# A change to a kernel

A Trainium2 kernel in raw Bass. Each change is traced through the code before it is run; then its result is given, and at the end why.

## The inputs

From the reference program:

~~~python
D_MODEL = 2048
BATCH = 1
SEQ = 256
DEPTH = 1
MIX_WIDTH = D_MODEL
HEAD_DIM = 128
ATTN_WIDTH = MIX_WIDTH // 2
ATTN_HEADS = ATTN_WIDTH // HEAD_DIM
POOL_WIDTH = MIX_WIDTH - ATTN_WIDTH
POOL_WINDOWS = (2, 4, 8, 16)
POOL_GROUPS = len(POOL_WINDOWS)
POOL_GROUP_WIDTH = POOL_WIDTH // POOL_GROUPS
IN_WIDTH = 3 * ATTN_WIDTH + POOL_WIDTH
MOBA_BLOCK = 256
MOBA_TOPK = 3
Q_CHUNK = 64
REL_BUCKETS = 32
REL_MAX_DIST = 1024
D_FF = 256 * ((8 * D_MODEL // 3 + 255) // 256)
CONV_WIDTH = 3
EPS = 1e-6
NEG = -1e30
DEPTH_2 = 2
N_META = 16
GRID_W = 64
EPS_2 = 1e-5
N_EVEN = (DEPTH_2 + 1) // 2
N_ODD = DEPTH_2 // 2
SSD_HEAD_DIM = 64
SSD_WIDTH = D_MODEL
SSD_HEADS = SSD_WIDTH // SSD_HEAD_DIM
SSD_GROUPS = 8
SSD_STATE = 128
SSD_GN = SSD_GROUPS * SSD_STATE
SSD_CONV = 5
SSD_CONV_CH = SSD_WIDTH + 2 * SSD_GN
CHUNK = 128
CONV_WIDTH_2 = D_MODEL
CONV_KERNEL = 31
IN_E = sum(IN_E_SIZES)
OUT_E = SSD_WIDTH + CONV_WIDTH_2
NA_HEAD_DIM = 64
NA_WIDTH = D_MODEL
NA_KH = 8
NA_KW = 16
def setup_inputs(seed=0):
    out = dict(first_inputs(seed))
    for name, value in second_inputs(seed + 1).items():
        if name != "x":
            out[name + "_2"] = value
    return out
def setup_inputs(seed=0):
    import zlib
    import numpy as np
    out = dict(_drawn_inputs(seed))
    spreads = {}
    factors = {'attn_norm_g': 3.832,
     'q_norm_g': 8.0,
     'k_norm_g': 8.0,
     'ffn_norm_g': 3.633,
     'conv_b': 7.642,
     'e_norm_g_2': 3.909,
     'e_conv_b_2': 3.938,
     'e_ssd_norm_g_2': 6.029,
     'e_dw_b_2': 8.0,
     'e_ln_g_2': 8.0,
     'e_ln_b_2': 8.0,
     'o_norm_g_2': 8.0,
     'o_rpb_2': 8.0,
     'final_norm_g_2': 22.183,
     'e_D_2': 64.0}
    for name, (base, spread) in spreads.items():
        noise = np.random.default_rng([zlib.crc32(name.encode()), seed]).standard_normal(out[name].shape)
        drawn = base * np.exp(spread * noise) if base else spread * noise
        out[name] = __import__('jax').numpy.asarray(drawn.astype(out[name].dtype))
    for name, factor in factors.items():
        out[name] = (out[name] * factor).astype(out[name].dtype)
    return out
~~~

## The kernel

This version passes the check below. Parts that the changes do not touch are left out, as marked.

~~~python
from contextlib import ExitStack
import concourse.bass as bass
import numpy as np
from concourse import mybir
P = 128
D = 2048
KT = D // P
META = 16
SEQ = 256
TOK = META + SEQ
HEADS = 8
FF = 5632
# ... lines 13 to 25 left out
NK, NR, NC, NS = 176, 88, 40, 44
# ... lines 27 to 34 left out
ADD, SUB, MUL, MAX = ALU.add, ALU.subtract, ALU.mult, ALU.max
PHASES = {
# ... lines 37 to 59 left out
SEGS = ((P, 0, 272), (P, 272, 144), (16, 416, 16))
FROM = ((0, P, 2 * P), (0, 0, 0))
BLOCKS = ((0, P, 2 * P), (TOK - P, TOK - 2 * P, 0))
DW = 432
class Slot:
    def __init__(self, phase, i, j, k, pair, add):
        self.phase, self.i, self.j, self.k, self.pair, self.add = phase, i, j, k, pair, add
    def at(self, per, extra):
        n = per * self.add + extra
        return self.pair * (2 * per) + n if not isinstance(self.pair, int) else 2 * per * self.pair + n
    def shifted(self, n):
        return Slot(self.phase, self.i, self.j + 12 * n, self.k + 6 * n, self.pair, self.add + n)
def slots(pair):
    return [Slot("ssd", pair, 12 * n, 6 * n, pair, n) for n in range(2)]
SLOT6, SLOT7 = Slot("ssd6", 0, 0, 0, 0, 6), Slot("ssd7", 0, 0, 0, 0, 7)
def program(nc, io):
    ctx = ExitStack()
    with ctx:
        base = 16512
        arena = [base]
        def at(name, cols, dtype=F32, offset=None):
            size = 2 if dtype == BF16 else 4
            shape, n = [P, cols], cols * size
            if offset is None:
                offset = arena[0]
                arena[0] += -(-n // 32) * 32
            return nc.alloc_sbuf_tensor_at(name, shape, dtype, offset=offset)
        raw = [at(f"raw{s}", CW) for s in range(RING)]
        whi = [at(f"whi{s}", CW, F32R) for s in range(RING)]
        wlo = [at(f"wlo{s}", CW, F32R) for s in range(RING)]
        x = at("x", KT * TOK)
        xhl = at("xhl", 2 * KT * XW, F32R)
        gaps = nc.alloc_sbuf_tensor_at("gaps", [P, KT * XW], F32, offset=arena[0] - 2 * KT * XW * 4)
        xh, xl = xhl[:, LINE:KT * XW], xhl[:, KT * XW + LINE:2 * KT * XW]
        LINES = 2 * LINE
        t2 = xhl[:, LINES:LINES + 2 * KT * SEQ]
        T0 = 3 * LINE
        th, tl = xhl[:, T0:T0 + KT * SEQ], xhl[:, T0 + KT * SEQ:T0 + 2 * KT * SEQ]
        Y = arena[0]
        arena[0] = Y + 2 * FT * SEQ * 4 + 256
        V0 = arena[0]
        vec = at("vec", NKEPT)
        ident = at("ident", P)
        ones = at("ones", P)
        tri = at("tri", 2 * DW, BF16)
        rs = [at("rs0", TOK)]
        S0 = arena[0]
        sq = at("sq", 2 * TOK)
        acc = at("acc", TOK)
        nv = at("nv", TOK)
        nt = at("nt", TOK)
        eps = at("eps", 2)
        U = arena[0]
        fhl = at("fhl", LINES + 2 * FT * SEQ, F32R, Y)
        f2 = fhl[:, LINES:LINES + 2 * FT * SEQ]
        ug = at("ug", SEQ + 2, F32, U)
        uv = at("uv", SEQ + 2, F32, U + 1056)
        cg = at("cg", SEQ, F32, S0)
        cv = at("cv", SEQ, F32, S0 + TOK * 4)
        a = Y + 32 * SEQ * 4 + LINES * 4
        b = a + 28288
        praw = at("praw", 8 * TOK, F32, a)
        pa = at("pa", 8 * TOK, F32, a + 8704)
        pb = at("pb", 6 * TOK, F32, a + 2 * 8704)
        poolw = [at("poolw0", 4 * SEQ, F32, a + 23936), at("poolw1", 4 * SEQ, F32, b + 24576)]
        corr = at("corr", 64, F32, a + 28032)
        btab = at("btab", HEADS * 384, F32, b)
        onehot = at("onehot", 384, F32, a + 8704)
        browt = at("browt", 384, F32, a + 2 * 8704)
        qk = at("qk", 512, F32, b + 12288)
        qkn = at("qkn", 512, F32, b + 14336)
        sqq = at("sqq", 512, F32, b + 16384)
        vq = at("vq", 512, F32, b + 18432)
        nq = at("nq", 512, F32, b + 20480)
        vt = at("vt", SEQ, F32, b + 22528)
        vr = at("vr", 2 * P, F32, b + 23552)
        xsq = [at(f"xsq{n}", 8 * TOK, F32, Y + n * 8704) for n in range(2)]
        sc = at("sc", 384, F32, U)
        pts = at("pts", 384, F32, S0)
        sm = at("sm", 8, F32, U + 1536)
        yah = at("yah", KT * TOK, F32R, Y)
        yal = at("yal", KT * TOK, F32R, Y + 17408)
        Y3 = Y + 34816 + KT * XW * 4
        zb = at("zb", KT * XW, F32, Y + 34816)
        uc = at("uc", KT * XW, F32, Y3)
        ybh = at("ybh", KT * XW, F32R, Y3)
        ybl = at("ybl", KT * XW, F32R, Y + 34816)
# ... lines 147 to 152 stand in the diff
        eb = [at(f"eb{n}", 2 * DW, F32, s0 + 28672 + n * 3456) for n in range(2)]
        xr = [at(f"xr{n}", 3 * SEQ, F32, s0 + 35584 + n * 3072) for n in range(2)]
        cbm = [at(f"cbm{n}", DW, F32, s0 + 41728 + n * 1728) for n in range(2)]
        ez = [at(f"ez{n}", TOK, F32, s0 + 45184 + n * 1088) for n in range(2)]
        dtx = at("dtx", TOK, F32, s0 + 47360)
        dta = at("dta", TOK, F32, s0 + 48448)
        dtb = at("dtb", TOK, F32, s0 + 49536)
        dtc = at("dtc", TOK, F32, s0 + 50624)
        pad5 = [at(f"pad5{n}", TOK + 4, F32, (s0 + 51712, s0 + 52832, s0 + 54016, V0 + -(-VECS["ffn_conv"][0] // 8) * 32)[n]) for n in range(4)]
        ea = at("ea", 8, F32, s0 + 53952)
        acs = at("acs", TOK, F32, U)
        dtr = at("dtr", 3 * 64, F32, U + 1088)
        acsr = at("acsr", 3 * 64, F32, U + 1088 + 768)
        za = [nv, nt]
        gt = at("gt", TOK, F32, w)
        vt2 = at("vt2", TOK, F32, w + 1088)
        zt = at("zt", TOK, F32, w + 2176)
        c31 = at("c31", TOK, F32, w + 3264)
        u31 = at("u31", TOK + 30, F32, w + 4352)
        lsum = at("lsum", TOK, F32, w + 5568)
        lacc = at("lacc", TOK, F32, w + 6656)
        ars = at("ars", TOK, F32, w + 7744)
        lt = [at(f"lt{n}", TOK, F32, w + 8832 + n * 1088) for n in range(2)]
        lsq = at("lsq", 2 * TOK, F32, w + 11008)
        ohl = at("ohl", LINES + 2 * KT * SEQ, F32R, Y)
        o2 = ohl[:, LINES:LINES + 2 * KT * SEQ]
        n0 = Y + 34816
        cmask = at("cmask", 4 * 2 * NC, F32, w + 13184)
        btr = at("btr", 2 * 192, F32, n0)
        btm = at("btm", 4 * NK, F32, n0 + 3072)
        qt = at("qt", SEQ, F32, n0 + 6144)
        kt_ = at("kt", 4 * 72, F32, n0 + 7168)
        nvt = at("nvt", 2 * NK, F32, n0 + 1536)
        nz = at("nz", SEQ, F32, n0 + 9344)
        nzs = at("nzs", SEQ, F32, n0 + 10368)
        nvr = at("nvr", 4 * P, F32, n0 + 11392)
        nsc = [at(f"nsc{n}", NK, F32, n0 + (13440, 14144, 36864, 37568)[n]) for n in range(4)]
        nps = [at(f"nps{n}", 2 * SEQ, F32, n0 + (15104, 38272)[n]) for n in range(2)]
        nst = at("nst", 12, F32, n0 + 18176)
        nez = at("nez", SEQ, F32, n0 + 18240)
        no = at("no", SEQ, F32, n0 + 19264)
        result = at("result", KT * SEQ, F32, n0 + 20480)
        brow = nc.dram_tensor("bias_row", (HEADS, 384), F32, kind="Internal").ap()
        brows = nc.dram_tensor("bias_rows", (P, HEADS * 384), F32, kind="Internal").ap()
        arows = nc.dram_tensor("decay_rows", (64, TOK), F32, kind="Internal").ap()
        nrows = nc.dram_tensor("rpb_rows", (2 * NPAIR, 7, 64 * P), F32, kind="Internal").ap()
        bank = [ctx.enter_context(nc.psum_tensor(f"bank{n}", [P, 512], F32)) for n in range(8)]
        tapped, peg, pez, psum_l = ([bank[3][:, 0:TOK], bank[4][:, 0:TOK]], bank[5][:, 0:TOK],
                                    bank[6][:, 0:TOK], bank[7][:, 0:TOK])
        pin_bank = [bank[n] for n in (0, 1, 7, 3, 4, 5, 0, 1)]
        four = (bank[1], bank[0], bank[4], bank[5])
        mean, lrs, squares = bank[3][:, 0:TOK], bank[7][:, 0:TOK], bank[7][:, 0:TOK]
        le = [bank[6][:, 0:TOK], bank[3][:, 0:TOK]]
        sems = {}
        def sem(name):
            if name not in sems:
                sems[name] = ctx.enter_context(nc.semaphore(name))
            return sems[name]
        for s_ in range(RING):
            sem(f"raw_in{s_}")
        def chunk(phase, i, j):
            return i * PHASES[phase][1] + (first(phase, 1) + j)
        def turn(phase, i, j):
            return i * (PHASES[phase][1] // RING) + (first(phase, 1) + j) // RING
        def tile(phase, i, k):
            return i * PHASES[phase][2] + (first(phase, 2) + k)
        def pbank(phase, k):
            return bank[(first(phase, 2) + k) % 2]
        def wait_chunk_done(eng, phase, i, j):
            eng.wait_ge(sem("chunk_done"), chunk(phase, i, j) + (1 + RING))
        def wait_lo(eng, phase, i, j):
            eng.wait_ge(sem("lo_done"), chunk(phase, i, j) + (1 + RING))
        class Chain:
            def __init__(self, eng, name):
                self.eng, self.sem, self.base = eng, sem(name), 0
                self.begin()
            def begin(self, i=0, per=0, start=0):
                self.i, self.per, self.start, self.k = i, per, start, 0
            def mark(self, ins):
                ins.then_inc(self.sem, 1)
# ... lines 233 to 257 left out
        def vcol(name, k=0, i=0, per=0, rows=P):
            o = VECS[name][0] + k
            if isinstance(i, int):
                return vec[0:rows, o + per * i:o + per * i + 1]
            return vec[0:rows, bass.ds(i * per + o, 1)]
        def ncol(t, k, i, per, rows=P):
            if isinstance(i, int):
                return t[0:rows, k + per * i:k + per * i + 1]
            return t[0:rows, bass.ds(i * per + k, 1)]
        ALL_FROM, ALL_TO = turn("xbc", 0, 0) + 1, turn("outb", 0, 0) + 1
        block = ctx.enter_context(nc.Block())
        def vslot(name, S, per, extra):
            return vcol(name, per * S.add + extra, S.pair, 2 * per)
        @block.sync
        def _(sp):
# ... lines 273 to 279 left out
            def stream(phase, weights, tiles, per_tile, width=CW, first_tile=0, between=()):
                n, chunks, _ = PHASES[phase]
# ... lines 282 to 328 left out
            for n, half in enumerate((1, 0)):
# ... lines 330 to 356 left out
            with sp.Fori(0, NPAIR) as i:
# ... lines 358 to 361 left out
                for h in range(2):
                    for r in range(4):
                        rows = nrows[bass.ds(i * 2 + h, 1), 3 - r:7 - r, 55:55 + 32 * (P - 1)]
                        rows = rows.rearrange("a r (c n) -> c (a r) n", n=P - 1)[:, :, 0:48]
                        sp.dma_start(btr[32 * r:32 * r + 32, 192 * h:192 * h + 192].rearrange(
                            "c (r n) -> c r n", r=4), rows).then_inc(sem("btr_in"), 16)
                for j in range(4, 8):
                    load("na", i, j, io["w_na"], 4, j // 2, (j % 2) * CW, CW)
            for n, (tile_, half) in enumerate(((0, 0), (1, 0), (2, 0), (0, 1), (1, 1), (2, 1), (3, 0), (3, 1))):
# ... lines 371 to 374 left out
            for n, (lo_, hi_) in enumerate(STORES):
# ... lines 376 to 380 left out
        def _(pool):
# ... lines 382 to 410 left out
            def mixed(g, src, shift):
                w_ = 2 << g
# ... lines 413 to 415 left out
                for n in (2 * g, 2 * g + 1):
                    mean_ = p3(src, n, n + 1, META, TOK, shift)
                    behind_chunk()
                    gch.mark(G.tensor_scalar(mean_, mean_, 1.0 / w_, None, MUL))
# ... lines 420 to 441 left out
            def clamp(g, k):
# ... lines 443 to 445 left out
                for h in range(2):
                    for n, (rows, o, w_) in enumerate(SEGS):
                        c, t0 = n * 64 + 4 * g + 2 * k + h, h * TOK + FROM[0][n]
                        ins = G.tensor_scalar(ef[k][0:rows, h * DW + o:h * DW + o + w_], bc[2 * k][0:rows, t0:t0 + w_],
                                              acsr[0:rows, c:c + 1], 0.0, SUB, ALU.min)
# ... lines 451 to 456 left out
            for n in range(2):
                for h in range(2):
                    G.memset(ef[n][:, h * DW + 416:h * DW + 432], 0.0)
                    G.memset(eb[n][:, h * DW + 416:h * DW + 432], 0.0)
# ... lines 461 to 503 left out
            for h in range(2):
                for b_ in range(2):
                    ins = G.memset(by_row(btm, (2 * h + b_) * NK, (0, NC)[b_], 4), 0.0)
            ins.then_inc(sem("meta_ready"), 1)
            pool.wait_ge(sem("meta_ready"), 1)
            with pool.Fori(0, NPAIR) as i:
                pool.wait_ge(sem("btr_in"), i * 128 + 128)
                pool.wait_ge(sem("btm_free"), i + 1)
                for h in range(2):
                    raw_ = btr[:, 192 * h:192 * h + 192].rearrange("p (r n) -> p r n", r=4)
                    for b_ in range(2):
                        m_ = cmask[:, 4 * NC * b_:4 * NC * (b_ + 1)].rearrange("p (r n) -> p r n", r=4)
                        from_ = raw_[:, :, (8, 0)[b_]:(8, 0)[b_] + NC]
                        ins = G.tensor_tensor(by_row(btm, (2 * h + b_) * NK, (4, 0)[b_], NC), from_, m_, ADD)
                    ins.then_inc(sem("btr_free"), 1)
        @block.scalar
        def _(act):
# ... lines 521 to 553 left out
            def residual(phase, ph):
                def body(i, last=False, begun=False):
                    for j in range(PHASES[phase][1]):
                        if not (last and j >= PHASES[phase][1] - LEAD) and not (begun and j == 0):
# ... lines 558 to 565 left out
                if phase == "naout":
                    with act.Fori(2, 7) as i:
                        body(i)
                    body(7, last=True)
# ... lines 570 to 682 left out
            def up(i, last=False):
# ... lines 684 to 700 left out
                if last:
# ... lines 702 to 708 left out
            up(43, last=True)
# ... lines 710 to 718 left out
            A.activation(ea[0:64, 0:1], vcol("a_log", rows=64), ACT.Exp)
# ... lines 720 to 726 left out
            def silu_x(S, q):
                act.wait_ge(sem("c5_ready"), S.at(4, 4 + q + 1))
                gate(cx[(S.add + 1) % 2][q][:, :], c5[q][:, :], ACT.Silu, "cx_ready")
            def relu(S, k):
# ... lines 731 to 733 left out
                for h in range(2):
                    for n, (rows, o, w_) in enumerate(SEGS):
                        t0 = h * TOK + FROM[1][n]
                        ins = A.activation(eb[k][0:rows, h * DW + o:h * DW + o + w_], bc[2 * k + 1][0:rows, t0:t0 + w_],
                                           ACT.Relu, scale=-1.0,
                                           bias=ncol(acsr, n * 64 + 32 + 2 * k + h + 4 * S.add, S.pair, 8, rows))
                ins.then_inc(sem("folded"), 1)
            def exps(S, v):
# ... lines 742 to 745 left out
                A.activation(e_[0:16, :, 416:DW], e_[0:16, :, 416:DW], ACT.Exp,
# ... lines 747 to 832 left out
            for n, S in enumerate(slots(0)):
# ... lines 834 to 936 left out
        def _(pe):
            T = nc.tensor
# ... lines 939 to 942 left out
            def product(phase, i, j, k, mh, ml, kts, width, off, n, start, stop, to=None, done=True):
# ... lines 944 to 948 left out
                for n_, kt in enumerate(kts):
                    r, o = kt % (4 if phase == "dt" else 8), kt * width + off
                    wh, wl = whi[s][:, r * P:r * P + P], wlo[s][:, r * P:r * P + P]
                    head, last = start and n_ == 0, stop and n_ == len(kts) - 1
# ... lines 953 to 955 left out
                    T.matmul(to_, wh, xh_, start=head, stop=False)
                    T.matmul(to_, wh, xl_, start=False, stop=False)
                    ins = T.matmul(to_, wl, xh_, start=False, stop=last)
                if done:
                    ins.then_inc(sem("chunk_done"), 1)
            def joined(phase, i, j, k, m2, kts, start, stop, to=None, done=True):
# ... lines 962 to 965 left out
                for n_, kt in enumerate(kts):
                    r, o = kt % 8, 2 * kt * SEQ
                    wh, wl = whi[s][:, r * P:r * P + P], wlo[s][:, r * P:r * P + P]
                    head, last = start and n_ == 0, stop and n_ == len(kts) - 1
                    both_, high_ = by_lines(m2[:, o:o + 2 * SEQ]), by_lines(m2[:, o:o + SEQ])
                    T.matmul(by_lines(pb_[:, :]), wh, both_, start=head, stop=False)
                    ins = T.matmul(by_lines(pb_[:, 0:SEQ]), wl, high_, start=False, stop=last)
# ... lines 973 to 982 left out
            def norm(n, cols=TOK):
                T.matmul(bank[2][:, 0:cols], ones[:, :], acc[:, 0:cols], start=True,
# ... lines 985 to 989 left out
            for kt in range(8):
                pe.wait_ge(sem("xs_ready"), kt + 1)
                if kt < 2:
                    wh, wl = whi[0][:, kt * P:kt * P + P], wlo[0][:, kt * P:kt * P + P]
                    o = kt * SEQ
                    T.matmul(bank[0][:, 0:SEQ], wh, th[:, o:o + SEQ], start=kt == 0, stop=False)
                    T.matmul(bank[0][:, 0:SEQ], wh, tl[:, o:o + SEQ], start=False, stop=False)
                    T.matmul(bank[0][:, 0:SEQ], wl, th[:, o:o + SEQ], start=False, stop=False)
# ... lines 998 to 1006 left out
            T.matmul(bank[6][0:HEADS, 0:384], vec[0:33, o_:o_ + HEADS], onehot[0:33, :], start=True,
# ... lines 1008 to 1019 left out
            def scores(h):
                pe.wait_ge(sem("qkn_ready"), h)
                T.matmul(bank[3][:, 0:P], qkn[:, 0:P], qkn[:, SEQ:SEQ + P], start=True, stop=False)
                T.matmul(bank[3][:, P:384], qkn[:, P:SEQ], qkn[:, SEQ:2 * SEQ], start=False,
                         stop=True).then_inc(sem("scores_done"), 1)
            def turn_probs(h):
                pe.wait_ge(sem("p_ready"), h)
                for n in range(3):
                    ins = T.transpose(bank[5][:, n * P:n * P + P],
                                      sc[:, (0, P, 2 * P)[n]:(0, P, 2 * P)[n] + P], ident[:, :])
                ins.then_inc(sem("pt_done"), 1)
            def values(h):
                pe.wait_ge(sem("pts_ready"), h)
                pe.wait_ge(sem("vr_ready"), h)
                T.matmul(bank[4][:, 0:SEQ], vr[:, 0:P], pts[:, 0:SEQ], start=True, stop=False)
                T.matmul(bank[4][:, P:SEQ], vr[:, P:2 * P], pts[:, SEQ:384], start=False,
                         stop=True).then_inc(sem("pv_done"), 1)
            def turn_values(h, i, k):
                pe.wait_ge(sem("bank_free"), tile("qkv", i, k) + 3)
                for n in range(2):
                    ins = T.transpose(bank[6][:, n * P:n * P + P], vt[:, n * P:n * P + P], ident[:, :])
                ins.then_inc(sem("vtr_done"), 1)
            def pooling(g):
# ... lines 1043 to 1045 left out
                for half in range(2):
                    for kc in range(2):
                        o = (g % 2 * 2 + kc) * SEQ + half * P
                        m = (2 * g + kc) * TOK + META
                        ins = T.matmul(bank[7][:, half * SEQ:half * SEQ + SEQ], poolw[g // 2][:, o:o + P],
                                       praw[:, m:m + SEQ], start=kc == 0, stop=kc == 1)
                ins.then_inc(sem("pool_mm"), 1)
            def qkv(i, before=True, pooled=False):
                for j in range(12):
# ... lines 1055 to 1061 left out
                    if jj == 4:
                        pe.wait_ge(sem("sqq_ready"), i * 2 + (m + 1))
                        T.matmul(bank[2][:, :], ones[:, :], sqq[:, :], start=True,
                                 stop=True).then_inc(sem("ssq_done"), 1)
                        if attn:
                            turn_probs(i * 2 + m)
                    if jj == 5 and attn:
                        values(i * 2 + m)
                    if pooled and jj in (0, 3):
                        pooling(2 * m + jj // 3)
            qkv(0, False)
            with pe.Fori(1, 3) as i:
                qkv(i)
            pe.wait_ge(sem("poolw_in"), 32)
            qkv(3, pooled=True)
            def mixing(n, part, kts, out=None, start=False, stop=False, done=True):
                joined("mix", part, n, n % 2, f2, kts, start, stop, out, done)
            pe.wait_ge(sem("pool_free"), 4)
            pe.wait_ge(sem("bank_free"), tile("mix", 0, 0) + 1)
            mixing(0, 0, range(8, 16), start=True)
            turn_values(8, 3, 5)
            pe.wait_ge(sem("bank_free"), tile("mix", 0, 1) + 1)
            mixing(1, 0, range(8, 16), start=True)
            scores(8)
            pe.wait_ge(sem("vq_ready"), 8)
            mixing(2, 0, range(8, 16), bank[2], start=True)
            mixing(3, 0, range(8, 16), bank[7], start=True)
            turn_probs(8)
            pe.wait_ge(sem("y_ready"), 7)
            mixing(0, 1, range(7), done=False)
            values(8)
            mixing(1, 1, range(7), done=False)
            pe.wait_ge(sem("y_ready"), 8)
            mixing(0, 1, (7,), stop=True)
            mixing(1, 1, (7,), stop=True)
            mixing(2, 1, range(8), bank[2], stop=True)
            mixing(3, 1, range(8), bank[7], stop=True)
            for j in range(4):
                if j % 2 == 0:
                    pe.wait_ge(sem("bank_free"), tile("mix", 2, j // 2) - 1)
                joined("mix", 2, j, j // 2, f2, ktiles(j), j % 2 == 0, j % 2 == 1)
            with pe.Fori(3, 8) as i:
                for j in range(4):
                    if j % 2 == 0:
                        pe.wait_ge(sem("bank_free"), tile("mix", i, j // 2) + 1)
                    joined("mix", i, j, j // 2, f2, ktiles(j), j % 2 == 0, j % 2 == 1)
            pe.wait_ge(sem("xs_ready"), 16 + 8)
            stream_up(0, 0)
            pe.wait_ge(sem("xs_ready"), 16 + 16)
            stream_up(0, 1)
            pe.wait_ge(sem("acc_done"), 2 + 32)
            norm(1)
            stream_up(0, 2)
            stream_up(0, 3)
            with pe.Fori(1, 44) as i:
                for j in range(4):
                    stream_up(i, j)
            def down(i):
                for j in range(12):
                    kts = ktiles(j, 6, FT)
                    pe.wait_ge(sem("f_ready"), kts[-1] + 1)
                    joined("down", i, j, j // 6, f2, kts, j % 6 == 0, j % 6 == 5)
            with pe.Fori(0, 8) as i:
                down(i)
            for j in range(4):
                pe.wait_ge(sem("xs_ready"), 32 + 4 * (j + 1))
                if j == 3:
                    pe.wait_ge(sem("acc_done"), 2 + 48)
                    norm(2)
                product("dt", 0, j, 0, xh, xl, ktiles(j, 4, 16, 4), XW, 0, TOK, j == 0, j == 3)
            pe.sem_inc(sem("y_done"), 2)
            for j in range(8):
                stream_x("xbc", 0, j)
            pe.wait_ge(sem("acs_ready"), 1)
            for d in range(2):
                for n, from_ in enumerate(BLOCKS[d]):
                    o = (3 * d + n) * 64
                    T.transpose(bank[3][0:BK[n], o:o + 64], dtx[0:64, from_:from_ + BK[n]], ident[0:64, 0:64])
                    ins = T.transpose(bank[4][0:BK[n], o:o + 64], acs[0:64, from_:from_ + BK[n]],
                                      ident[0:64, 0:64])
# ... lines 1142 to 1153 stand in the diff
                pe.wait_ge(sem("masked"), S.at(1, 1))
                for d in range(2):
                    for k in range(2):
                        x_ = cx[S.add % 2][2 + k]
                        for n in range(2):
                            T.transpose(bank[4 + d][:, n * SEQ + k * P:n * SEQ + k * P + P],
                                        x_[:, BLOCKS[d][n]:BLOCKS[d][n] + P], ident[:, :])
                        o = d * SEQ + k * P
                        ins = T.transpose(bank[6][0:16, o:o + P], x_[:, BLOCKS[d][2]:BLOCKS[d][2] + 16],
                                          ident[:, :])
                ins.then_inc(sem("xt_done"), 1)
            def outputs(S, v):
                k, d = divmod(v, 2)
                if k == 0:
                    pe.wait_ge(sem("xr_ready"), S.at(2, d + 1))
                pe.wait_ge(sem("m_ready"), S.at(4, v + 2))
                e_ = (ef, eb)[d][k]
                for n, (_, o, w_) in enumerate(SEGS):
                    for h in range(2):
                        c, t0 = n * SEQ + k * P + 64 * h, FROM[d][n]
                        ins = T.matmul(bank[2 + k][64 * h:64 * h + 64, t0:t0 + w_], xr[d][:, c:c + 64],
                                       e_[:, h * DW + o:h * DW + o + w_], start=d == 0 and n == 0,
                                       stop=d == 1 and n == 2)
                ins.then_inc(sem("y_done"), 1)
            def slot(S, begin=False, end=False):
                def chunk_(j):
                    stream_x(S.phase, S.i, S.j + j)
                chunk_(0)
                chunk_(1)
                if begin:
                    similarity(S)
                chunk_(2)
                if begin:
                    chunk_(3)
                    pe.wait_ge(sem("dtr_ready"), 1)
                turning(S)
                if not begin:
                    chunk_(3)
                if end:
                    for k in range(2):
                        outputs(S, 2 * k)
                        outputs(S, 2 * k + 1)
                        stream_x("glu", 0, k)
                    return
                chunk_(4)
                chunk_(5)
                chunk_(6)
                if begin:
                    chunk_(7)
                for v in range(4):
                    outputs(S, v)
                if not begin:
                    chunk_(7)
                chunk_(8)
                chunk_(9)
                similarity(S.shifted(1))
                chunk_(10)
                chunk_(11)
            for n, S in enumerate(slots(0)):
                slot(S, begin=n == 0)
            with pe.Fori(1, 3) as i:
                for S in slots(i):
                    slot(S)
            slot(SLOT6)
            slot(SLOT7, end=True)
            for j in range(2, 12):
                stream_x("glu", 0, j)
            with pe.Fori(1, 8) as i:
                for j in range(12):
                    stream_x("glu", i, j)
            pe.wait_ge(sem("acc_done"), 2 + 64)
            norm(3)
            pe.wait_ge(sem("ya_ready"), 16)
            def outa(i, begin=False, spread=False):
                for j in range(8):
                    k = j // 2
                    if j % 2 == 0:
                        if not begin:
                            pe.wait_ge(sem("bank_free"), tile("outa", i, k) - 1)
                        elif k < 2:
# ... lines 1234 to 1236 left out
                    if begin and j == 3:
                        pe.wait_ge(sem("lsum_ready"), 1)
                        T.matmul(mean, ones[:, :], lsum[:, :], start=True,
                                 stop=True).then_inc(sem("mean_done"), 1)
                    if spread and j == 3:
                        pe.wait_ge(sem("lacc_ready"), 1)
                        T.matmul(bank[2][:, 0:TOK], ones[:, :], lacc[:, :], start=True,
# ... lines 1244 to 1253 left out
            def nscores(i):
                pe.wait_ge(sem("bank_free"), tile("na", i, 0) + 2)
                for b_ in range(2):
                    for h in range(2):
                        keys = kt_[64 * h:64 * h + 64, :].rearrange("p (r n) -> p r n", r=4)[:, :, 28 * b_:28 * b_ + NS]
                        out = bank[3 + 2 * b_ + h][:, 0:NK].rearrange("p (r n) -> p r n", r=4)
                        T.matmul(out, qt[64 * h:64 * h + 64, b_ * P:b_ * P + P], keys, start=True,
                                 stop=True).then_inc(sem("nscores_done"), 1)
            def nturn(i):
                pe.wait_ge(sem("np_ready"), i * 4)
                for h in range(2):
                    for b_ in range(2):
                        p_ = nsc[2 * b_ + h]
                        for n in range(2):
                            o = n * SEQ + b_ * P
                            ins = T.transpose(bank[3 + 2 * h][0:NR, o:o + P], p_[:, n * NR:n * NR + NR], ident[:, :])
                    ins.then_inc(sem("npt_done"), 1)
            def nvalues(i, back=0):
                pe.wait_ge(sem("nps_ready"), i * 2 - back * 2)
                pe.wait_ge(sem("nvr_ready"), i - back)
                for b_ in range(2):
                    for n in range(2):
                        for h in range(2):
                            c = (2 * b_ + n) * P + 64 * h
                            ins = T.matmul(bank[7][64 * h:64 * h + 64, b_ * P:b_ * P + P], nvr[0:NR, c:c + 64],
                                           nps[h][0:NR, n * SEQ + b_ * P:n * SEQ + b_ * P + P],
                                           start=n == 0, stop=n == 1)
                ins.then_inc(sem("npv_done"), 1)
            def nvturn():
                for n in range(4):
                    ins = T.transpose(bank[2][0:NR, n * P:n * P + P], nvt[:, n * NR:n * NR + NR], ident[:, :])
# ... lines 1285 to 1334 left out
            def last_products(i, last=False):
                for j in range(4):
                    if j % 2 == 0:
                        pe.wait_ge(sem("bank_free"), tile("naout", i, j // 2) + 1)
                    if last and j == 3:
                        pe.wait_ge(sem("acc_done"), 2 + 95)
                        T.matmul(bank[2][:, META:TOK], ones[:, :], acc[:, META:TOK], start=True, stop=False)
                    if last and j > 1:
# ... lines 1343 to 1347 left out
            last_products(7, last=True)
            pe.wait_ge(sem("sq_done"), 96)
            T.matmul(bank[2][:, META:TOK], ones[:, :], sq[:, TOK + META:2 * TOK], start=False,
                     stop=True).then_inc(sem("ss_done"), 1)
        @block.vector
        def _(dve):
# ... lines 1354 to 1433 left out
            a_, b_ = xsq[0], xsq[1]
# ... lines 1435 to 1438 left out
            ch.mark(V.tensor_tensor(b_[:, 0:4 * TOK], b_[:, 0:4 * TOK], b_[:, 4 * TOK:8 * TOK], ADD))
            split("pin", 0, 3)
            ch.wait()
            ch.link(V.tensor_tensor(a_[:, 0:4 * TOK], a_[:, 0:4 * TOK], b_[:, 0:4 * TOK], ADD))
# ... lines 1443 to 1564 left out
            def residual(phase, ph, off, n, gain=None):
# ... lines 1566 to 1585 left out
                def body(i, last=False, begun=False):
                    half = PHASES[phase][1] // 2
                    for j in range(PHASES[phase][1]):
                        if phase != "outb" and not (last and j >= PHASES[phase][1] - LEAD) and not (begun and j == 0):
                            split(phase, i, j)
                        if last and phase == "naout" and j == 3:
# ... lines 1592 to 1594 left out
                if phase == "naout":
# ... lines 1596 to 1611 left out
                    body(7, last=True)
# ... lines 1613 to 1651 left out
                                               in1=c[:, :], op0=MUL, op1=ADD))
                return V.scalar_tensor_tensor(out=c[:, :], in0=u[:, 2:SEQ + 2],
                                              scalar=vcol("ffn_conv", 4 * k + 2, i, 8),
                                              in1=c[:, :], op0=MUL, op1=ADD)
            def up(i, last=False):
                split("up", i, 1)
                halves(i, 1, 0, ug[:, 2:SEQ + 2])
                split("up", i, 2)
                taps(ug, cg, 0, i).then_inc(sem("cg_ready"), 1)
                split("up", i, 3)
                halves(i, 3, 1, uv[:, 2:SEQ + 2])
                if last:
                    split("down", 0, 0)
                else:
                    split("up", i, 4)
                ch.link(taps(uv, cv, 1, i))
                dve.wait_ge(sem("eg_up"), i + 1)
                ch.link(V.tensor_tensor(cg[:, :], nt[:, 0:SEQ], cv[:, :], MUL))
                both_of(cg[:, :], *pair_at(f2, 0, i, 1)).then_inc(sem("f_ready"), 1)
            up(0)
            ch.end()
            with dve.Fori(1, 43) as i:
                ch.begin(i, 7, 1)
                up(i)
            ch.end(42)
            up(43, last=True)
            ch.end()
            residual("down", 2, META, SEQ, "g_even")
            split("dt", 0, 0)
            split("dt", 0, 1)
            norm_begin(2, EPS2)
            split("dt", 0, 2)
            norm_end(2, rs[0])
            ch.link(V.memset(acc[:, :], 0.0))
            split("dt", 0, 3)
            H = slice(0, 64)
            wait_chunk_done(dve, "dt", 0, 3)
            freed("dt", 0, 0, V.tensor_tensor(dtx[H, :], pbank("dt", 0)[H, 0:TOK], rs[0][H, :], MUL))
            ch.link(V.tensor_scalar(dtx[H, :], dtx[H, :], vcol("dt_bias", rows=64), None, ADD))
            ch.link(V.tensor_scalar(dta[H, :], dtx[H, :], -1.0, None, MUL))
            V.tensor_tensor(dta[H, :], dta[H, :], dtx[H, :], MAX).then_inc(sem("dt_abs"), 1)
            split("xbc", 0, 0)
            ch.end()
            def series(first, last):
                for n in range(first, last - 1, -1):
                    ch.link(V.scalar_tensor_tensor(out=dtc[H, :], in0=dtc[H, :], scalar=2.0 / (2 * n + 1),
                                                   in1=dtb[H, :], op0=ADD, op1=MUL))
            def dt_ratio():
                dve.wait_ge(sem("dt_exp"), 1)
                ch.link(V.tensor_scalar(dtc[H, :], dtb[H, :], 2.0, None, ADD))
                ch.link(V.reciprocal(dtc[H, :], dtc[H, :]))
                ch.link(V.tensor_tensor(dta[H, :], dtb[H, :], dtc[H, :], MUL))
            def dt_square():
                ch.link(V.tensor_tensor(dtb[H, :], dta[H, :], dta[H, :], MUL))
                ch.link(V.tensor_scalar(dtc[H, :], dtb[H, :], 2.0 / 17, None, MUL))
                series(7, 7)
            def dt_softplus():
                ch.link(V.scalar_tensor_tensor(out=dtc[H, :], in0=dtc[H, :], scalar=2.0, in1=dta[H, :],
                                               op0=ADD, op1=MUL))
                ch.link(V.scalar_tensor_tensor(out=dtx[H, :], in0=dtx[H, :], scalar=0.0, in1=dtc[H, :],
                                               op0=MAX, op1=ADD))
                ch.link(V.tensor_scalar(dta[H, :], dtx[H, :], ea[H, 0:1], -1.0, MUL, MUL))
            def dt_sums():
                ch.link(V.tensor_tensor_scan(acs[H, :], dta[H, :], dta[H, :], 0.0, ADD, ALU.bypass))
                V.tensor_tensor(acs[32:64, :], dta[32:64, :], acs[32:64, :],
                                SUB).then_inc(sem("acs_ready"), 1)
            def low(S, j):
                split(S.phase, S.i, S.j + j)
            def evac_x(S, q):
                scaled(S.phase, S.i, S.j + 5 + 2 * q, S.k + 2 + q, pad5[q][:, 2:TOK + 2], rs[0])
            def taps_x(S, q):
                dve.wait_ge(sem("c5_begun"), S.at(4, 4 + q + 1))
                for n in range(1, 5):
                    ins = V.scalar_tensor_tensor(out=c5[q][:, :], in0=pad5[q][:, n:n + TOK],
                                                 scalar=vslot("conv5", S, 24, 24 + 6 * q + n), in1=c5[q][:, :],
                                                 op0=MUL, op1=ADD)
                    if n < 4:
                        ch.link(ins)
                ins.then_inc(sem("c5_ready"), 1)
            def masked(S):
# ... lines 1732 to 1738 stand in the diff
                dve.wait_ge(sem("xt_done"), S.at(1, 1))
                dve.wait_ge(sem("y_done"), S.at(4, 2))
                for d in range(2):
                    if isinstance(S.pair, int):
                        o = S.at(12, 96 * d)
                        dt_ = dtr[:, o:o + 12]
                    else:
                        dt_ = dtr[:, bass.ds(S.at(12, 96 * d), 12)]
                    dt_ = dt_.rearrange("p (h n) -> p n h", n=3)
                    V.tensor_tensor(
                        xr[d][0:16, 2 * SEQ:3 * SEQ].rearrange("p (h c) -> p h c", h=4),
                        bank[6][0:16, d * SEQ:d * SEQ + SEQ].rearrange("p (h c) -> p h c", h=4),
                        dt_[0:16, 2, :].unsqueeze(2).to_broadcast([16, 4, 64]), MUL)
                    V.tensor_tensor(
                        xr[d][:, 0:2 * SEQ].rearrange("p (n h c) -> p n h c", n=2, h=4),
                        bank[4 + d][:, :].rearrange("p (n h c) -> p n h c", n=2, h=4),
                        dt_[:, 0:2, :].unsqueeze(3).to_broadcast([P, 2, 4, 64]),
                        MUL).then_inc(sem("xr_ready"), 1)
            def weights(S, v):
                k, d = divmod(v, 2)
                if v == 0:
                    dve.wait_ge(sem("masked"), S.at(1, 1))
                dve.wait_ge(sem("e_done"), S.at(4, v + 1))
                e_ = (ef, eb)[d][k][:, :].rearrange("p (h n) -> p h n", h=2)
                for rows, o, w_ in ((P, 0, 416), (16, 416, 16)):
                    s_ = cbm[d][0:rows, o:o + w_].unsqueeze(1).to_broadcast([rows, 2, w_])
                    ins = V.tensor_tensor(e_[0:rows, :, o:o + w_], e_[0:rows, :, o:o + w_], s_, MUL)
                ins.then_inc(sem("m_ready"), 1)
            def evac_z(S, k):
                scaled(S.phase, S.i, S.j + 2 * k + 1, S.k + k, za[k][:, :], rs[0])
            def gated(S, k):
                dve.wait_ge(sem("ez_ready"), S.at(2, k + 1))
                dve.wait_ge(sem("y_done"), S.at(4, 2 * k + 4))
                ch.link(V.scalar_tensor_tensor(out=za[k][:, :], in0=cx[S.add % 2][2 + k][:, :],
                                               scalar=vslot("d_skip", S, 2, k),
                                               in1=bank[2 + k][:, 0:TOK], op0=MUL, op1=ADD))
                V.tensor_tensor(za[k][:, :], za[k][:, :], ez[k][:, :], MUL).then_inc(sem("y1_ready"), 1)
            def low_y(S, k):
                dve.wait_ge(sem("y1_ready"), S.at(2, k + 1))
                both(za[k][:, :], tok(yah, k + 2 * S.add, S.pair, 4, 0, TOK),
                     tok(yal, k + 2 * S.add, S.pair, 4, 0, TOK), vslot("g_ssd", S, 2, k)
                     ).then_inc(sem("ya_ready"), 1)
                add_square(k, S.at(2, 16 * 3 + k))
            def slot(S, begin=False, end=False):
                p, n = S.shifted(-1), S.shifted(1)
                if begin:
                    low(S, 0)
                    taps_x(p, 3)
                    masked(S)
                    low(S, 1)
                    evac_z(S, 0)
                    clamp_first()
                    low(S, 2)
                    evac_z(S, 1)
                    turned(S)
                    low(S, 3)
                    weights(S, 0)
                    weights(S, 1)
                    low(S, 4)
                else:
                    evac_x(p, 3)
                    low(S, 0)
                    taps_x(p, 3)
                    low(S, 1)
                    weights(S, 0)
                    evac_z(S, 0)
                    low(S, 2)
                    weights(S, 1)
                    low(S, 3)
                    turned(S)
                    evac_z(S, 1)
                weights(S, 2)
                if not end and not begin:
                    low(S, 4)
                weights(S, 3)
                if end:
                    gated(S, 0)
                    gated(S, 1)
                    low_y(S, 0)
                    low_y(S, 1)
# ... lines 1819 to 1850 left out
            def clamp_first():
                dve.wait_ge(sem("bc_in2"), 16)
                dve.wait_ge(sem("borders_ready"), 1)
                for h in range(2):
                    for n, (rows, o, w_) in enumerate(SEGS):
                        c, t0 = n * 64 + 2 + h, h * TOK + FROM[0][n]
                        ins = V.tensor_scalar(ef[1][0:rows, h * DW + o:h * DW + o + w_], bc[2][0:rows, t0:t0 + w_],
                                              acsr[0:rows, c:c + 1], 0.0, SUB, ALU.min)
# ... lines 1859 to 1893 left out
            for n, S in enumerate(slots(0)):
# ... lines 1895 to 2003 left out
            def nsoft_in(i, m):
                b_, h = divmod(m, 2)
# ... lines 2006 to 2008 left out
                o = (2 * h + b_) * NK
# ... lines 2010 to 2038 left out
            def keyed(i, j, k, to, r_):
                wait_chunk_done(dve, "na", i, j)
                from_ = pbank("na", k)
                if to is nvt:
                    meta, rows, dims = [[216, 2], [NS, 4], [1, 4]], [[172, 2], [NS, 4], [1, NC]], [[24, 2], [64, 4], [1, NC]]
                else:
                    meta, rows, dims = [[68, 2], [72, 4], [1, 4]], [[72, 4], [1, 64]], [[64, 4], [1, 64]]
                twice = [[0, 2], [4, 4], [1, 4]]
                V.tensor_tensor(view(to[:, 0:META], meta), view(from_[:, 0:META], twice), view(r_[:, 0:META], twice), MUL)
                freed("na", i, k, V.tensor_tensor(view(to[:, 4:TOK], rows), view(from_[:, META:TOK], dims),
# ... lines 2049 to 2110 left out
def _cols(a):
    if a.ndim == 1:
        return a.reshape(-1, P).T
# ... lines 2114 to 2118 left out
def _layout(i):
# ... lines 2120 to 2129 left out
    rel = _rows(np.concatenate([i["rel_bias"].T, np.ones((1, HEADS), f)], axis=0))
# ... lines 2131 to 2162 left out
    tri = np.concatenate([(t_[:, f:f + w_] - s_ - r) * q >= 0
                          for q, blocks, from_ in ((1, BLOCKS[0], FROM[0]), (-1, BLOCKS[1], FROM[1]))
                          for (_, _, w_), s_, f in zip(SEGS, blocks, from_)], axis=1).astype(int)
# ... lines 2166 to 2199 left out
~~~

## The check

Each version is built for the chip and then run in the instruction-level simulator with its race detector on. The run must end, and the outputs must be finite and agree with the reference within bounds. A version can fail by a data race, a semaphore race, a deadlock, NaN or inf, wrong values, a read of memory that it has not written, or a refusal by the build. The simulator fills memory that was never written with NaN and refuses most reads of bytes that still belong to an earlier tile.

## Change 1, to the kernel above

~~~diff
--- before.py
+++ after.py
@@ -147,6 +147,7 @@
         w = Y3 + KT * XW * 4
         s0 = Y + 34816
         cx = [[at(f"cx{p}{q}", TOK, F32, s0 + (4 * p + q) * 1088) for q in range(4)] for p in range(2)]
+        bnext = [at(f"bnext{p}", 2 * TOK, F32, s0 + 4 * p * 1088) for p in range(2)]
         c5 = [at(f"c5{n}", TOK, F32, s0 + 8704 + n * 1088) for n in range(4)]
         bc = [at(f"bc{v}", 2 * TOK, F32, s0 + 13056 + v * 2176) for v in range(4)]
         ef = [at(f"ef{n}", 2 * DW, F32, s0 + 21760 + n * 3456) for n in range(2)]
@@ -1142,12 +1143,12 @@
             ins.then_inc(sem("dt_turned"), 1)
             def similarity(S):
                 pe.wait_ge(sem("cx_ready"), S.at(4, 2))
-                b_, c_ = cx[S.add % 2][0], cx[S.add % 2][1]
-                for d in range(2):
-                    for n, (rows, o, w_) in enumerate(SEGS):
-                        s_, t0 = BLOCKS[d][n], FROM[d][n]
-                        ins = T.matmul(bank[6 + d][0:rows, o:o + w_], b_[:, s_:s_ + rows], c_[:, t0:t0 + w_],
-                                       start=True, stop=True)
+                b_, c_ = bnext[S.add % 2], cx[S.add % 2][1]
+                for d, n in ((0, 0), (0, 1), (0, 2), (1, 0), (1, 1)):
+                    _, o, w_ = SEGS[n]
+                    s_, t0 = BLOCKS[d][n], FROM[d][n]
+                    ins = T.matmul(bank[6 + d][:, o:o + w_], b_[:, s_:s_ + P], c_[:, t0:t0 + w_], start=True,
+                                   stop=True)
                 ins.then_inc(sem("cb_done"), 1)
             def turning(S):
                 pe.wait_ge(sem("cx_ready"), S.at(4, 4))
@@ -1732,7 +1733,8 @@
                 dve.wait_ge(sem("cb_done"), S.at(1, 1))
                 for d in range(2):
                     V.tensor_tensor(cbm[d][:, 0:416], bank[6 + d][:, 0:416], tri[:, d * DW:d * DW + 416], MUL)
-                    ins = V.tensor_tensor(cbm[d][0:16, 416:DW], bank[6 + d][0:16, 416:DW],
+                    last = 0 if d else 416
+                    ins = V.tensor_tensor(cbm[d][0:16, 416:DW], bank[6][0:16, last:last + 16],
                                           tri[0:16, d * DW + 416:d * DW + DW], MUL)
                 ins.then_inc(sem("masked"), 1)
             def turned(S):
~~~

### Trace

1. The diff, hunk by hunk.
 - `bnext = [at(f"bnext{p}", 2 * TOK, F32, s0 + 4 * p * 1088) ...]` adds two SBUF names at fixed offsets.
 - `similarity` takes its stationary operand from `bnext[S.add % 2]`. The six matmuls become five, over `(0,0),(0,1),(0,2),(1,0),(1,1)`, each with 128 output rows. Banks 6 and 7 are touched, and `cb_done` now rides on matmul (1,1).
 - `masked` takes the 16-by-16 corner from `bank[6][0:16, last:last+16]`, with `last` 416 for d=0 and 0 for d=1. `masked` still rides on the last instruction.

2. Extent of the new names. `cx[p][q]` lies at s0 + (4p+q)·1088 and holds TOK = 272 fp32, which is 1088 bytes.
 - For p=0, `bnext0` covers s0+0 to s0+2176: exactly `cx[0][0]`, then `cx[0][1]`.
 - For p=1, it covers s0+4352 to s0+6528: exactly `cx[1][0]` and `cx[1][1]`.
 - Columns 0..271 are B and columns 272..543 are C. `cx[p][2]` begins at +2176 and is not reached. The explicit offset leaves `arena[0]` unmoved, so space does not grow.

3. Operand ranges for the five matmuls, from `BLOCKS = ((0,128,256),(144,16,0))` and `FROM = ((0,128,256),(0,0,0))`.
 - (0,0): `b_[:,0:128]`, `c_[:,0:272]`, out bank 6 columns 0..271.
 - (0,1): `b_[:,128:256]`, `c_[:,128:272]`, width 144, out columns 272..415.
 - (0,2): `b_[:,256:384]`, `c_[:,256:272]`, width 16, out columns 416..431.
 - (1,0): `b_[:,144:272]`, `c_[:,0:272]`, out bank 7 columns 0..271.
 - (1,1): `b_[:,16:144]`, `c_[:,0:144]`, out bank 7 columns 272..415.
 Only (0,2) leaves B: columns 272..383 are tokens 0..111 of C. The highest index, 383, is below 544. Outputs stay inside 512 columns of one bank, and operands are fp32 in SBUF with 128 contraction rows, legal for TensorE.

4. Do the extra stationary columns spoil rows 0..15 of (0,2)? A matmul computes `lhsT.T @ rhs`, so row r depends only on stationary column r. Rows 0..15 come from B tokens 256..271, as before. Rows 16..127 are C-by-C products, finite data from written bytes. The readers of bank 6 columns 416..431 in `masked` take `[0:16, ...]` only, so the surplus rows are never consumed.

5. Are the bytes written before this read? The writer of these bytes is `gate(cx[(S.add + 1) % 2][q][:, :], c5[q][:, :], ACT.Silu, "cx_ready")`, whole 272-column tiles under the name `cx`, never under `bnext`. Bytes at these addresses are therefore written, whatever name reads them. The wait `pe.wait_ge(sem("cx_ready"), S.at(4, 2))` asks for two increments of the slot: for slot 0 that is 2, for pair 1 add 0 it is 8+2=10, for slot 7 it is 4·7+2=30. The printed `silu_x(S, q)` bears q=0 and q=1 as the first two, and the old code needed exactly those two tiles, B as `b_` and C as `c_`. Thus the C columns that (0,2) adds are already covered by the wait that covers `c_`.

6. Could the alias count as another tile's bytes? The names are static allocations at fixed addresses, and `gaps` over `xhl` shows that such overlays build. `bnext` is never written by itself, so no later owner replaces `cx`; its bytes are the latest `cx` data. Whether the simulator keeps ownership by name for such allocations is not shown in the printed lines, so a little doubt stays.

7. Overwrite of `cx` while PE reads. The next writes to `cx[p][0..1]` come from ACT, and the guarding lines are partly left out. Both old and new code read both tiles entire up to the `cb_done` instruction. The Trainium skill's TensorE page states that MATMULs start and complete in program order, so `cb_done` on (1,1) still marks the end of all five. A guard that follows `cb_done` loses nothing.

8. Is the dropped (1,2) replaced by equal values? The old one was `b_[:,0:16]` against `c_[:,0:16]` into bank 7 rows 0..15, columns 416..431. Now d=1 reads `bank[6][0:16, 0:16]`, which is the corner of (0,0): B tokens 0..15 against C tokens 0..15. The product is the same. The mask slice `tri[0:16, d*DW+416 : d*DW+DW]` is unchanged: for d=1, columns 848..863. For d=0, `last`=416 is the old read.

9. Accumulation bits. Every matmul has `start=True, stop=True`. As the PSUM page of the Trainium skill has it, `first_mm` clears bits but not data, so (0,1) and (0,2) leave the data of (0,0) intact. Nothing later accumulates on these regions before rewriting them. The corner in bank 6 columns 0..15 survives until DVE reads it.

10. Does the longer DVE use of bank 6 meet a PE write? DVE order is now bank 6, bank 6, bank 7, bank 6, then `masked`. The next PE writer of bank 6 is `turning`, writing `bank[6][0:16, o:o+P]` after `pe.wait_ge(sem("masked"), S.at(1, 1))`. That increment sits on the very instruction that makes the new read, so the read is finished. Between `cb_done` and that wait, PE issues `chunk_(2)`, and `chunk_(3)` for `begin`, or chunks 10, 11, 0..2 otherwise; `pbank` puts those in banks 0 and 1. No collision follows.

11. Does the taller write of (0,2) reach someone still using bank 6 rows 16..127? Matmul (0,0) already wrote all 128 rows of that bank, so the quadrants are the same ones. From one slot to the next, `similarity(S.shifted(1))` follows `outputs`, which waits on `xr_ready` `S.at(2, d+1)` for both d; those follow the DVE reads of bank 6 in `turned`. The order holds for slots 0, 3 and 6 alike.

12. Bank 7 columns 416..431 are now unwritten by `similarity`. `masked` reads `bank[7][:, 0:416]` and no longer the corner, so no stale read arises there. Semaphore counts are unchanged: one `cb_done` and one `masked` per slot.

13. Weighing: values, bounds, ordering and counts all close. The riskiest new access is `b_[:, 256:384]` running into C through `bnext`; it is closed by the `cx_ready` wait `S.at(4, 2)`. The forecast is a pass, with residual doubt over the alias.

Verdict before the run: it passes the check (chance of passing: 87 in 100).

### Result

The version read memory that it had not written, or went out of bounds.

~~~text
RuntimeError: Attempt to read data for sbuf tensor bnext0_114 (id: 71) accessed memory that's potentially conflicting with
  - cx00_106 (line 86, 
~~~

## Trying a fix

The message, cut after "line 86,", refuses a read through `bnext0` whose bytes potentially conflict with `cx00`. Both names start at `s0`: `cx00` covers 1088 bytes and `bnext0` 2176. ScalarE writes `cx[(S.add + 1) % 2][q][:, :]`, so the bytes belong to the separate tensors `cx00` and `cx01`. In `similarity`, `b_ = bnext[S.add % 2]` then reads them under a name that nothing writes. The added allocation together with that line set this off. Step 6 left ownership as a doubt and step 5 assumed that any name may read. The repair has to give the B and C writes and the matmul reads one owner. Changing only `b_` cannot do so, because (0,2) spans B and C. The same slip exists for `bnext1`, so both `p` are mended at the allocation.

~~~diff
--- before.py
+++ after.py
@@ -147,6 +147,7 @@
         w = Y3 + KT * XW * 4
         s0 = Y + 34816
-        cx = [[at(f"cx{p}{q}", TOK, F32, s0 + (4 * p + q) * 1088) for q in range(4)] for p in range(2)]
         bnext = [at(f"bnext{p}", 2 * TOK, F32, s0 + 4 * p * 1088) for p in range(2)]
+        cx = [[bnext[p][:, q * TOK:q * TOK + TOK] if q < 2 else at(f"cx{p}{q}", TOK, F32, s0 + (4 * p + q) * 1088)
+               for q in range(4)] for p in range(2)]
         c5 = [at(f"c5{n}", TOK, F32, s0 + 8704 + n * 1088) for n in range(4)]
         bc = [at(f"bc{v}", 2 * TOK, F32, s0 + 13056 + v * 2176) for v in range(4)]
~~~

ScalarE now writes B and C into slices of the same `bnext` tensor that TensorE reads, so no second owner is left. Addresses, semaphore counts and space stay as they were, and slicing a slice already occurs with `th` and `f2`. The remaining risk is a left-out use of `cx[p][0]` or `cx[p][1]` that needs a tensor and not a slice, or a second fault in the moved corner. Both look unlikely. Chance of passing: 87 in 100.

The patched version passed the check.

The passing run confirms that one owner for the bytes of B and C satisfies the check, with the five matmuls and the moved corner kept; the patched version was not run on a chip. Addresses, instructions and waits stay the same, so the patch only quiets the check. It gives up no overlap and no part of the change. That left-out uses of `cx[p][0]` and `cx[p][1]` accept a slice was a guess, which the build bears out.

## Why change 1 failed

The deciding rule is the check's own: it refuses most reads of bytes that still belong to an earlier tile, and the message applies it to two static names at one address. Before the change the matmuls read B through `cx[S.add % 2][0]`, the name that its writer uses.

By the code only the checker objects: the bytes are the same, and `pe.wait_ge(sem("cx_ready"), S.at(4, 2))` covers both tiles. A chip holds addresses, not names.

The trace in hindsight. Step 5 went wrong: "Bytes at these addresses are therefore written, whatever name reads them." It found that the writer uses the name `cx`, then treated names as irrelevant, although the check states that most reads of bytes of an earlier tile are refused.

Step 6 asked the right question but leaned on `gaps` over `xhl` and left only a little doubt. That pair shows at most that overlapping allocations build, since no printed line reads `gaps` after a write through `xhl`. "`bnext` is never written by itself, so no later owner replaces `cx`" was the fault itself, taken as a comfort. The diff showed it: `bnext` occurs in its allocation and in one read, nowhere as a destination. The kernel already had the safe form, with views such as `th` made by slicing one tensor.

Step 13 passed this on as residual doubt at 87. The deciding steps that hold are 2 to 4 and 8 on the arithmetic, and 7 and 10 on the order. The patched version, which keeps the same addresses, the five matmuls and the `masked` lines, passes.

To carry over. When a change adds a second static SBUF name over existing bytes, check that those bytes are written under the new name before it is read. If the writer uses the old name, this simulator refuses most such reads, even where address, value and order are right.
